# A change to a kernel

A Trainium2 kernel in raw Bass. Each change is traced through the code before it is run; then its result is given, and at the end why.

## The inputs

From the reference program:

~~~python
D_MODEL = 1024
BATCH = 1
SEQ = 2048
DEPTH = 2
DEC_BATCH = 8
DEC_SEQ = 8
PAST_LEN = 16384
PAGE_SIZE = 128
N_PAIRS = DEPTH // 2
GLA_HEADS = 4
GLA_DK = D_MODEL // 16
GLA_DV = D_MODEL // 8
GLA_RANK = 16
GLA_TAU = 16.0
RET_HEADS = 4
RET_DK = D_MODEL // 16
RET_DV = D_MODEL // 8
AB_CHUNK = 64
ROPE_BASE = 10000.0
GDN_HEADS = 8
GDN_DK = D_MODEL // 8
GDN_DV = D_MODEL // 8
CONV_W = 4
CONV_CH = GDN_HEADS * (2 * GDN_DK + GDN_DV)
GDN_CHUNK = 64
EPS = 1e-6
kernel_name = "hybrid_gla_retnet_gdn_adaln_step"
F32 = jnp.float32
_drawn_inputs = setup_inputs
def setup_inputs(seed: int = 0) -> dict:
    key = jax.random.key(seed)
    ks = jax.random.split(key, 24)
    nrm = jax.random.normal
    n_ab = 2 * GLA_HEADS * GLA_DK + 2 * GLA_HEADS * GLA_DV + GLA_RANK + 2 * RET_HEADS * RET_DK + 2 * RET_HEADS * RET_DV
    w_ab = GLA_HEADS * GLA_DV + RET_HEADS * RET_DV
    n_c = CONV_CH + GDN_HEADS * GDN_DV + 2 * GDN_HEADS
    w_c = GDN_HEADS * GDN_DV
    dt = jnp.exp(jax.random.uniform(ks[20], (N_PAIRS, GDN_HEADS), minval=np.log(1e-3), maxval=np.log(1e-1)))
    return {
        "x_prompt": nrm(ks[0], (BATCH, SEQ, D_MODEL), F32),
        "x_sample": nrm(ks[1], (DEC_BATCH, DEC_SEQ, D_MODEL), F32),
        "state_gla": 0.1 * nrm(ks[2], (N_PAIRS, DEC_BATCH, GLA_HEADS, GLA_DK, GLA_DV), F32),
        "state_ret": 0.1 * nrm(ks[3], (N_PAIRS, DEC_BATCH, RET_HEADS, RET_DK, RET_DV), F32),
        "state_delta": 0.1 * nrm(ks[4], (N_PAIRS, DEC_BATCH, GDN_HEADS, GDN_DK, GDN_DV), F32),
        "state_conv": nrm(ks[5], (N_PAIRS, DEC_BATCH, CONV_W - 1, CONV_CH), F32),
        "c_prompt": nrm(ks[6], (BATCH, D_MODEL), F32),
        "c_sample": nrm(ks[7], (DEC_BATCH, D_MODEL), F32),
        "w_ada": nrm(ks[8], (DEPTH, D_MODEL, 3 * D_MODEL), F32) * D_MODEL ** -0.5,
        "b_ada": 0.02 * nrm(ks[9], (DEPTH, 3 * D_MODEL), F32),
        "g_pre": 1.0 + 0.02 * nrm(ks[10], (DEPTH, D_MODEL), F32),
        "g_post": 1.0 + 0.02 * nrm(ks[11], (DEPTH, D_MODEL), F32),
        "w_in_ab": nrm(ks[12], (N_PAIRS, D_MODEL, n_ab), F32) * D_MODEL ** -0.5,
        "w_gla_gate_up": nrm(ks[13], (N_PAIRS, GLA_RANK, GLA_HEADS * GLA_DK), F32) * GLA_RANK ** -0.5,
        "b_gla_gate": 0.1 * nrm(ks[14], (N_PAIRS, GLA_HEADS * GLA_DK), F32),
        "g_norm_gla": 1.0 + 0.02 * nrm(ks[15], (N_PAIRS, GLA_DV), F32),
        "g_norm_ret": 1.0 + 0.02 * nrm(ks[16], (N_PAIRS, RET_DV), F32),
        "w_out_ab": nrm(ks[17], (N_PAIRS, w_ab, D_MODEL), F32) * w_ab ** -0.5,
        "w_in_c": nrm(ks[18], (N_PAIRS, D_MODEL, n_c), F32) * D_MODEL ** -0.5,
        "conv_c": nrm(ks[19], (N_PAIRS, CONV_W, CONV_CH), F32) * CONV_W ** -0.5,
        "a_log_c": jnp.log(jax.random.uniform(ks[21], (N_PAIRS, GDN_HEADS), minval=1.0, maxval=16.0)),
        "dt_bias_c": dt + jnp.log(-jnp.expm1(-dt)),
        "g_norm_c": 1.0 + 0.02 * nrm(ks[22], (N_PAIRS, GDN_DV), F32),
        "w_out_c": nrm(ks[23], (N_PAIRS, w_c, D_MODEL), F32) * w_c ** -0.5,
    }
def setup_inputs(seed=0):
    import zlib
    import numpy as np
    out = dict(_drawn_inputs(seed))
    spreads = {}
    factors = {'g_post': 3.959, 'g_norm_gla': 5.89, 'g_norm_ret': 5.768, 'g_norm_c': 7.105}
    for name, (base, spread) in spreads.items():
        noise = np.random.default_rng([zlib.crc32(name.encode()), seed]).standard_normal(out[name].shape)
        drawn = base * np.exp(spread * noise) if base else spread * noise
        out[name] = __import__('jax').numpy.asarray(drawn.astype(out[name].dtype))
    for name, factor in factors.items():
        out[name] = (out[name] * factor).astype(out[name].dtype)
    return out
~~~

## The kernel

This version passes the check below. Parts that the changes do not touch are left out, as marked.

~~~python
from contextlib import ExitStack
import numpy as np
import concourse.bass as bass
from concourse import mybir
F32 = mybir.dt.float32
BF16, F16 = mybir.dt.bfloat16, mybir.dt.float16
ALU = mybir.AluOpType
ACT = mybir.ActivationFunctionType
P = 128
D = 1024
KT = D // P
BLK = 512
TPB = BLK // P
# ... lines 14 to 22 left out
N_AB, N_C = 3088, 4112
CONV = 4
NCH = 24
# ... lines 26 to 75 left out
TABLE = {}
# ... lines 77 to 83 left out
class Phase:
    def __init__(self, nc, name):
        self.nc, self.name, self.sems = nc, name, []
        self.stack = ExitStack()
    def sb(self, name, shape, dt=F32):
        return self.stack.enter_context(self.nc.sbuf_tensor(f"{self.name}_{name}", shape, dt))
    def banks(self, names):
        return [self.stack.enter_context(self.nc.psum_tensor(f"{self.name}_{n}", [P, 512], F32)) for n in names]
    def sem(self, name):
        s = self.nc.alloc_semaphore(f"{self.name}_{name}")
# ... lines 94 to 101 left out
class Steps:
    def __init__(self, eng, sem):
        self.eng, self.sem, self.k, self.base = eng, sem, 0, 0
    def turn(self, base):
        self.base, self.k = base, 0
    def link(self, ins, tick=None):
        ins.then_inc(self.sem, 1)
        self.k += 1
        self.eng.wait_ge(self.sem, self.base + self.k)
        if tick:
            self.eng.sem_inc(tick, 1)
    def close(self, per_turn):
        assert self.k == per_turn, (self.k, per_turn)
def wait(eng, sem, value):
    if not (isinstance(value, int) and value <= 0):
        eng.wait_ge(sem, value)
def wait_apart(eng, sem, value, tick):
    wait(eng, sem, value)
    eng.sem_inc(tick, 1)
def load_tables(eng, sem, dst, names, table_d):
    at = 0
    for c0, w in runs(names):
        eng.dma_start(dst[:, at:at + w], table_d[:, c0:c0 + w]).then_inc(sem, 16)
        at += w
def runs(names):
    out = []
    for n in names:
        c0, w = TABLE[n]
        if out and sum(out[-1]) == c0:
            out[-1] = (out[-1][0], out[-1][1] + w)
        else:
            out.append((c0, w))
    return out
def table_views(dst, names):
    at, out = 0, {}
    for n in names:
        w = TABLE[n][1]
        out[n] = dst[:, at:at + w]
        at += w
    return out
def width(names):
    return sum(TABLE[n][1] for n in names)
# ... lines 144 to 149 stand in the diff
        self.nc, self.layer, self.io, self.modT = nc, layer, io, modT
        self.w, self.mod, self.gpre, self.gpost, self.gp, self.gs, self.cT = w, mod, gpre, gpost, gp, gs, cT
        self.ident, self.sel, self.sel_s = ident, sel, sel_s
        self.psM, self.psT, self.psG, self.ring = psM, psT, psG, len(w)
        s = ph.sem
        self.w_in = [s(f"c_w_in{i}") for i in range(self.ring)]
        self.half_in = [[s(f"c_half_in{j}{e}") for e in range(2)] for j in range(3)] if self.ring == 4 else None
        self.small_in, self.mm, self.chain, self.mod_ready = s("c_small_in"), s("c_mm"), s("c_chain"), s("c_mod_ready")
        self.modtr, self.modT_ready, self.spread, self.gate_ready, self.out, self.even_turned = (
            s(n) for n in ("c_modtr", "c_modT_ready", "c_spread", "c_gate_ready", "c_out", "c_even_turned"))
# ... lines 160 to 163 left out
    def load(self, eng, n):
        if n >= self.ring:
            eng.wait_ge(self.mm, n - self.ring + 1)
        src = self.io["w_ada"][self.layer].rearrange("(k p) n -> p k n", p=P)[:, :, n * 512:(n + 1) * 512]
        eng.dma_start(self.w[n % self.ring], src).then_inc(self.w_in[n % self.ring], 16)
    def load_halves(self, eng, j):
        if 2 * j >= self.ring:
            eng.wait_ge(self.mm, 2 * j - self.ring + 2)
        src = self.io["w_ada"][self.layer].rearrange("(k p) n -> p k n", p=P)
        for e in range(2):
            ks = slice(e * KT // 2, (e + 1) * KT // 2)
            for n in (2 * j, 2 * j + 1):
                eng.dma_start(self.w[n % self.ring][:, ks, :], src[:, ks, n * 512:(n + 1) * 512]).then_inc(self.half_in[j][e], 16)
    def load_small(self, eng):
        l = self.layer
        for e in range(2):
            bias = self.io["b_ada"][l:l + 1, :].rearrange("o (j e n) -> o j e n", j=3, e=2)[:, :, e, :]
            eng.dma_start(self.mod[self.rows(e)].rearrange("c (j n) -> c j n", j=3), bias.to_broadcast([C9, 3, 512])).then_inc(self.small_in, 16)
            for dst, src in ((self.gpre, "g_pre"), (self.gpost, "g_post")):
                eng.dma_start(dst[self.rows(e)], self.io[src][l:l + 1, e * 512:(e + 1) * 512].to_broadcast([C9, 512])).then_inc(self.small_in, 16)
# ... lines 184 to 187 left out
        before = [i for i in range(j) if self.psM[i] is self.psM[j]]
# ... lines 189 to 226 left out
    def spread_gates(self, pe, js=range(4)):
        pe.wait_ge(self.mod_ready, 6)
        for j in js:
# ... lines 230 to 232 left out
            if before:
                pe.wait_ge(self.gate_ready, before[-1] + 1)
            sel, n = (self.sel, P) if j < 2 else (self.sel_s, NS)
            self.nc.tensor.matmul(self.psG[j][0:n, :], sel[self.rows(j), :], self.part(4 + j % 2), start=True, stop=True).then_inc(self.spread, 1)
    def gates(self, act, js=range(4)):
        for j in js:
            act.wait_ge(self.spread, j + 1)
            dst, rows = (self.gp, P) if j < 2 else (self.gs, NS)
            act.activation(dst[:, (j % 2) * 512:(j % 2 + 1) * 512], self.psG[j][0:rows, :], ACT.Copy).then_inc(self.gate_ready, 1)
    def store(self, sp):
        sp.wait_ge(self.gate_ready, 2)
        sp.dma_start(self.io["gate_p"][self.layer], self.gp).then_inc(self.out, 16)
        sp.wait_ge(self.gate_ready, 4)
        sp.dma_start(self.io["gate_s"][self.layer], self.gs).then_inc(self.out, 16)
class Prep:
    def __init__(self, nc, ph, layer, x_prompt, x_sample, modT, ident, nt, pst, keep, room=None):
# ... lines 249 to 256 left out
        self.rs = ph.sb("rstd", [P, 2])
# ... lines 258 to 265 left out
        self.hi_done, self.lo_done = s("h_hi"), s("h_lo")
        self.half_set, self.tick = s("half_set"), s("tick")
    def at(self, b):
        return self.rooms[b] if b >= 2 and b == len(self.rooms) - 1 else self.rooms[b % 2]
    def load(self, sp, t, par, n):
        src = self.xp[bass.ts(t, P), :] if n == P else self.xs
        sp.dma_start(self.x[par][0:n, :], src).then_inc(self.x_in[par], 16)
# ... lines 273 to 294 left out
    def rstd(self, pool, t, par, n):
        wait_apart(pool, self.sq, t + 1, self.tick)
        pool.tensor_scalar(self.ms[0:n, par:par + 1], self.ss[0:n, par:par + 1], 1.0 / D, EPS, ALU.mult, ALU.add).then_inc(self.msd, 1)
        pool.wait_ge(self.msd, t + 1)
        pool.tensor_tensor(self.rs[0:n, par:par + 1], self.ms[0:n, par:par + 1], self.mhalf[0:n, :], ALU.pow).then_inc(self.rsd, 1)
# ... lines 300 to 312 left out
        dst = self.room[:, 0:4, t * P:(t + 1) * P]
# ... lines 314 to 316 left out
        dst = self.room[:, 4:8, t * P:(t + 1) * P]
        dve.tensor_copy(dst, self.pst[1][:].rearrange("p (k n) -> p k n", n=P)).then_inc(self.hf_v, 1)
    def first_low(self, act, modT_ready, m_a, m_v, hi):
        m, raw, h = self.modT, self.room, self.at(0)
# ... lines 321 to 336 left out
    def first_high(self, dve, modT_ready, m_v, hi, lo_p, lo_v):
        m, raw, h = self.modT, self.room, self.at(0)
# ... lines 339 to 345 left out
        for k in (1, 3, 5, 7):
# ... lines 347 to 349 left out
            dve.tensor_tensor(h[1][:, k, :], raw[:, k, :], h[0][:, k, :], ALU.subtract).then_inc(lo_v, 1)
        dve.wait_ge(lo_v, KT // 2)
        dve.wait_ge(lo_p, KT // 2)
        dve.sem_inc(self.lo_done, TPB)
        dve.sem_inc(self.h_ready, 1)
    def first_rest(self, pool, hi, lo_p):
        h = self.at(0)
        for k in (0, 2, 4, 6):
            pool.wait_ge(hi, k + 1)
            pool.tensor_tensor(h[1][:, k, :], self.room[:, k, :], h[0][:, k, :], ALU.subtract).then_inc(lo_p, 1)
    def first_tiles_done(self, eng):
        for sem in (self.sq, self.msd, self.rsd, self.xnd, self.tr, self.hf_a, self.hf_v, self.hi_done, self.lo_done):
            eng.sem_inc(sem, TPB)
        eng.sem_inc(self.h_ready, 1)
        for sem in self.x_in:
            eng.sem_inc(sem, 16 * TPB // 2)
    def modulate_low(self, act, t):
        act.wait_ge(self.tr, t + 1)
        wait(act, self.lo_done, t)
# ... lines 369 to 373 left out
    def modulate_high(self, dve, t):
        dve.wait_ge(self.tr, t + 1)
        wait(dve, self.lo_done, t)
# ... lines 377 to 381 left out
    def modulate_sample(self, dve, chain, t):
        dve.wait_ge(self.tr, t + 1)
        wait(dve, self.lo_done, t)
# ... lines 385 to 394 left out
    def split_hi(self, act, t, low, col, n, room):
# ... lines 396 to 398 left out
        act.activation(room[0][:, :, col:col + n], self.hf[:, :, 0:n], ACT.Copy).then_inc(self.hi_done, 1)
    def split_lo(self, pool, t, col, n, room):
        pool.wait_ge(self.hi_done, t + 1)
        pool.tensor_tensor(room[1][:, :, col:col + n], self.hf[:, :, 0:n], room[0][:, :, col:col + n], ALU.subtract
                           ).then_inc(self.lo_done, 1)
class Weights:
    def __init__(self, nc, ph, src, units, slots, stage=None, place=None):
        self.src, self.units, self.slots = src.rearrange("(k p) n -> p k n", p=P), units, slots
        if place is None:
            self.w = [ph.sb("w_hi", [P, KT, src.shape[1]], F16), ph.sb("w_lo", [P, KT, src.shape[1]], F16)]
        self.place = place or (lambda e, c0, m: self.w[e][:, :, c0:c0 + m])
        self.stage = stage or [ph.sb(f"stage{i}", [P, KT, P]) for i in range(slots)]
        self.stage_in = [ph.sem(f"stage_in{i}") for i in range(slots)]
        self.hi_done, self.lo_done = ph.sem("w_hi"), ph.sem("w_lo")
    def load(self, eng, u):
        if u < len(self.units):
            c0, m = self.units[u]
            wait(eng, self.lo_done, u - self.slots + 1)
            eng.dma_start(self.stage[u % self.slots][:, :, 0:m], self.src[:, :, c0:c0 + m]).then_inc(self.stage_in[u % self.slots], 16)
    def hi(self, act, u, load=True):
        if load:
            self.load(act, u + self.slots - 1)
        if u < len(self.units):
            c0, m = self.units[u]
            act.wait_ge(self.stage_in[u % self.slots], 16 * (u // self.slots + 1))
            act.activation(self.place(0, c0, m), self.stage[u % self.slots][:, :, 0:m], ACT.Copy).then_inc(self.hi_done, 1)
    def lo(self, eng, u):
        if u < len(self.units):
            c0, m = self.units[u]
            eng.wait_ge(self.hi_done, u + 1)
            eng.tensor_tensor(self.place(1, c0, m), self.stage[u % self.slots][:, :, 0:m], self.place(0, c0, m),
                              ALU.subtract).then_inc(self.lo_done, 1)
class RowWeights:
    def __init__(self, ph, src, keep, stage, free):
        self.src, self.stage, self.free = src, stage, free
        room = keep[:].bitcast(F16).rearrange("p (u e n) -> p u e n", u=KT, e=2)
        self.w = [room[:, :, e, :] for e in range(2)]
        self.stage_in = [ph.sem(f"row_in{i}") for i in range(2)]
        self.hi_done, self.lo_done = ph.sem("row_hi"), ph.sem("row_lo")
    def at(self, u):
        return (u + KT // 2) % KT
    def load(self, eng, u):
        if u < KT:
            wait(eng, self.lo_done, u - 1)
            eng.dma_start(self.stage[u % 2], self.src[self.at(u) * P:(self.at(u) + 1) * P, :]).then_inc(self.stage_in[u % 2], 16)
    def hi(self, act, u):
        act.wait_ge(*self.free[u // 4])
        self.load(act, u + 1)
        act.wait_ge(self.stage_in[u % 2], 16 * (u // 2 + 1))
        act.activation(self.w[0][:, self.at(u), :], self.stage[u % 2], ACT.Copy).then_inc(self.hi_done, 1)
    def lo(self, pool, u):
        pool.wait_ge(self.hi_done, u + 1)
        pool.tensor_tensor(self.w[1][:, self.at(u), :], self.stage[u % 2], self.w[0][:, self.at(u), :], ALU.subtract).then_inc(self.lo_done, 1)
def halves(room):
    k = room.shape[1]
# ... lines 454 to 459 stand in the diff
        for i, (a, b) in enumerate(PASSES):
            last = nc.tensor.matmul(dst, lhs(a, k), rhs(b, k), start=(k == 0 and i == 0), stop=(k == KT - 1 and i == len(PASSES) - 1))
    return last
def phase_in_ab(nc, io, modT, seq):
    io["raw"], io["keep"] = ExitStack(), ExitStack()
    raw_next = io["raw_next"] = io["raw"].enter_context(nc.sbuf_tensor("raw_next", [P, KT, BLK], F32))
    first_names = ["sel", "sel_s", "ident"]
    tab0 = io["raw"].enter_context(nc.sbuf_tensor("tab0", [P, width(first_names)], F32))
    io["keep32"] = io["keep"].enter_context(nc.sbuf_tensor("keep32", [P, 8 * D], F32))
    ph = Phase(nc, "inab")
    nb, nt = seq // BLK, seq // P
# ... lines 471 to 477 left out
    pre_in = ph.sem("pre_in")
    wgu, wgu_zero = ph.sb("wgu", [P, 2 * P]), ph.sem("wgu_zero")
# ... lines 480 to 494 left out
    psM = ph.banks(["m0", "m1"])
    tab_in, first_in, small_in, out = ph.sem("tab_in"), ph.sem("first_in"), ph.sem("small_in"), ph.sem("out")
    UNITS = [(1536, 16)] + [(c0 + i * P, P) for c0 in (0, 1552, 512, 2064, 1024, 2576) for i in range(4)]
    TOKCOL = (512, 2064, 1024, 2576)
    w_chan = [ph.sb("wc_hi", [P, KT, 2 * 512 + 16], F16), ph.sb("wc_lo", [P, KT, 2 * 512 + 16], F16)]
    w_room = ph.sb("wt", [P, 2 * 4 * KT * 256])
    w_tok = [w_room[:, e * 8192:(e + 1) * 8192].bitcast(F16).rearrange("p (i k n) -> p i k n", i=4, k=KT) for e in range(2)]
    def chan_at(c0):
        return 16 + c0 if c0 < 512 else (0 if c0 == 1536 else 528 + c0 - 1552)
    def place(e, c0, m):
        for i, t0 in enumerate(TOKCOL):
            if t0 <= c0 < t0 + 512:
                return w_tok[e][:, i, :, c0 - t0:c0 - t0 + m]
        return w_chan[e][:, :, chan_at(c0):chan_at(c0) + m]
    weights = Weights(nc, ph, io["w_in_ab"], UNITS, 2, place=place)
    cs_in = ph.sem("cs_in")
    mm, evac = ph.sem("mm"), ph.sem("evac")
    gate_l, centred, decays = ph.sem("gate_l"), ph.sem("centred"), ph.sem("decays")
    u_done, r_done, u_free, r_free = ph.sem("u_done"), ph.sem("r_done"), ph.sem("u_free"), ph.sem("r_free")
    vz_out = [ph.sem(f"vz_out{n}") for n in range(4)]
    act_chain, dve_chain = ph.sem("act_chain"), ph.sem("dve_chain")
    prep = Prep(nc, ph, 0, io["x_prompt"], io["x_sample"], modT, tv["ident"], nt, pst, io["keep32"], raw_next)
    prep.rooms += [None] * (nb - 2) + [[y[:, e, BLK // 2:BLK].bitcast(dt).rearrange("p (k n) -> p k n", k=KT)
                                        for e, dt in enumerate((BF16, F16))]]
# ... lines 519 to 524 stand in the diff
    vz_flat, r_flat, rs_flat = (a[:].rearrange("p i n -> p (i n)") for a in (vz, r, rs))
    c9, c_silu = vz_flat[0:C9, 0:D], vz_flat[0:C9, D:2 * D]
# ... lines 527 to 529 left out
    cond = Cond(nc, ph, 0, io, modT, ring, w_room[:, 12288:12288 + 1536], w_room[:, 15360:15360 + 512], r_flat[:, 0:512],
                r_flat[:, D:2 * D], rs_flat[0:NS, 0:D], cT, tv["ident"], tv["sel"], tv["sel_s"],
                (psM[0], psM[1], psM[0]), bank[3], (psM[1], psM[0], psM[1], psM[0]))
    block = ph.block()
    GATES = {1: (0, 1), 3: (2, 3)}
    def order(n):
        return (*range(11), *range(15, 15 + (4 * TPB if n == BLK else 2)))
    TURN = (4, 10, 18, 24)
    SQUARE, LOW, HI = (1, 7, 15, 20), (5, 15, 19, 25), (8, 17, 22, 28)
    HI_S = 16
# ... lines 540 to 545 stand in the diff
        if g < 5:
            return (g - 1) * P, P, g
        return 1552 + (g - 7) * P, P, g - 2
    @block.sync
    def _(sp):
# ... lines 551 to 563 left out
        for t in range(2):
            sp.wait_ge(prep.tr, t + 1)
            prep.load(sp, t + 4, t, P)
# ... lines 567 to 571 left out
        for n in range(4):
            sp.sem_inc(vz_out[n], 16)
# ... lines 574 to 579 stand in the diff
                if tc < len(next_loads):
                    t, par, rows = next_loads[tc]
                    if rows:
# ... lines 583 to 588 stand in the diff
            if n == BLK:
                sp.dma_start(io["dec0"][:, bass.ds(b * TPB, TPB), :], dec[:]).then_inc(out, 16)
            else:
                sp.dma_start(io["dec0_s"], dec_s[:]).then_inc(out, 16)
            if n == BLK:
# ... lines 594 to 599 stand in the diff
            if n == NS:
                for j in range(2):
# ... lines 602 to 609 left out
            for j in range(4 * tiles):
                i, tc = divmod(j, tiles)
                sp.wait_ge(evac, RING + b * G + 11 + j + 1)
# ... lines 613 to 628 stand in the diff
        sp.wait_ge(mm, G * nb)
        for i in range(4):
            sp.wait_ge(vz_out[i], 16 + 16 * TPB)
        sp.dma_start(pre[0].rearrange("p (g n) -> p g n", g=8), io["qk0"][:, :, 0:P].rearrange("g p n -> p g n")).then_inc(pre_in, 16)
        sp.dma_start(pre[1], io["v0"][0:P, :]).then_inc(pre_in, 16)
        sp.dma_start(pre[2], io["z0"][0:P, :]).then_inc(pre_in, 16)
# ... lines 635 to 640 stand in the diff
    @block.gpsimd
    def _(pool):
# ... lines 643 to 645 left out
        for t in range(TPB):
            prep.rstd(pool, t, t % 2, P)
        pool.wait_ge(cond.mm, 4)
        for u in (0, 1):
            weights.lo(pool, u)
        prep.first_rest(pool, first_hi, first_lo_p)
        for u in range(2, AHEAD):
            weights.lo(pool, u)
        for g in order(BLK):
            for tc in range(TPB):
                if g == SQUARE[tc]:
                    prep.rstd(pool, TPB + tc, tc % 2, P)
                if g == HI[tc]:
                    prep.split_lo(pool, TPB + tc, tc * P, P, prep.at(1))
# ... lines 660 to 668 stand in the diff
            rows_out.lo(pool, u)
    @block.scalar
    def _(act):
# ... lines 672 to 674 left out
        act.activation(cT[:], bank[3][:, 0:KT * C9].rearrange("p (k c) -> p k c", c=C9), ACT.Copy).then_inc(cT_ready, 1)
# ... lines 676 to 683 left out
        weights.load(act, 0)
        weights.load(act, 1)
        weights.hi(act, 0, False)
        weights.hi(act, 1, False)
        weights.load(act, 2)
# ... lines 689 to 697 left out
        def groups(b, n, next_square, first=False, rows_at={}):
            chain.turn(2 * b)
            for q, g in enumerate(order(n)):
                src = bank[q % RING]
                act.wait_ge(mm, b * G + q + 1)
                if g == 0:
                    wait(act, centred, b)
                    wait(act, decays, b)
                    act.activation(glr[:, 0:n], src[:, 0:n], ACT.Copy).then_inc(evac, 1)
                elif g < 5:
                    if g == 1:
                        act.wait_ge(u_free, b + 1)
                    act.activation(u[:, g - 1, 0:n], src[:, 0:n], ACT.Copy).then_inc(evac, 1)
                elif g < 7:
                    act.activation(y[:, g - 5, 0:n], src[:, 0:n], ACT.Identity, bias=bgu[:, g - 5:g - 4]).then_inc(evac, 1)
                elif g < 11:
                    if g == 7:
                        act.wait_ge(r_free, b + 1)
                    act.activation(r[:, g - 7, 0:n], src[:, 0:n], ACT.Copy).then_inc(evac, 1)
                else:
                    j = g - 15
                    act.wait_ge(vz_out[j % 4], 16 * (b * TPB + j // 4 + 1))
                    act.activation(vz[:, j % 4, :], src[:], ACT.Copy if j < (2 * TPB if n == BLK else 1) else ACT.Silu).then_inc(evac, 1)
# ... lines 721 to 736 left out
                for tc, (t, rows) in enumerate(next_square):
                    if g == SQUARE[tc]:
# ... lines 739 to 741 left out
                    if g == (HI[tc] if rows == P else HI_S):
                        if rows == NS:
                            act.wait_ge(decays, b + 1)
                        prep.split_hi(act, t, t + 1 if rows == P else nt, tc * P, rows, prep.at(b + 1))
                if first:
                    for i in unit_at.get(g, ()):
# ... lines 748 to 753 stand in the diff
        def next_half(b, tc):
            return 2 * b + tc // 2
# ... lines 756 to 761 stand in the diff
    @block.vector
    def _(dve):
# ... lines 764 to 777 left out
        for g in range(2):
            for t in range(TPB):
                dve.tensor_copy(dec[:, t, 2 + g:3 + g], tv["retd"][:, g:g + 1])
# ... lines 781 to 786 stand in the diff
                if tc < len(next_tiles):
                    t, rows = next_tiles[tc]
                    prep.norm(dve, t, tc % 2, rows)
            def high(tc):
                if tc < len(next_tiles):
                    if next_tiles[tc][1] == P:
# ... lines 793 to 799 stand in the diff
            for g in range(2):
                scan = dve.tensor_tensor_scan(l[:, g, 0:n], reset, y[:, g, 0:n], 0.0, ALU.mult, ALU.add)
            chain.link(scan)
            if n == BLK:
                l8 = l[:].rearrange("p g (t n) -> p (g t) n", n=P)
                y8 = y[:].rearrange("p g (t n) -> p (g t) n", n=P)
                dve.tensor_tensor(y8, l8, bc(l8[:, :, P // 2 - 1:P // 2], [P, 2 * TPB, P]), ALU.subtract).then_inc(centred, 1)
            else:
# ... lines 808 to 820 stand in the diff
                other = part ^ 1
# ... lines 822 to 831 stand in the diff
                    rg = r[:, g, :].rearrange("p (t n) -> p t n", n=P)
                    last = dve.tensor_tensor(rg, rg, bc(d4[:, g:g + 1, :], [P, TPB, P]), ALU.mult)
# ... lines 834 to 845 stand in the diff
    def _(pe):
        pe.wait_ge(first_in, 16 * len(runs(first_names)))
# ... lines 848 to 861 left out
        def need(unit):
            if unit not in seen:
                seen.add(unit)
                pe.wait_ge(weights.lo_done, unit + 1)
# ... lines 866 to 868 left out
        def groups(b, n, next_tiles, first=False):
            if not first:
                pe.wait_ge(prep.lo_done, min(TPB * (b + 1), nt + 1))
            h = prep.at(b)
            for q, g in enumerate(order(n)):
# ... lines 874 to 886 left out
                elif g < 5 or 7 <= g < 11:
                    c0, m, unit = chan(g)
                    need(unit)
                    at = chan_at(c0)
# ... lines 891 to 917 left out
class Finish:
    def __init__(self, nc, ph, banks, w_src, stage, dst_p, dst_s, w=None):
        self.nc, self.banks, self.dst_p, self.dst_s = nc, banks, dst_p, dst_s
        if w is None:
            self.weights = Weights(nc, ph, w_src, [(i * P, P) for i in range(D // P)], len(stage), stage)
        self.w = w or self.weights.w
        self.oT_hi, self.oT_lo = ph.sb("oT_hi", [P, H, P], BF16), ph.sb("oT_lo", [P, H, P], F16)
        self.junk = ph.sb("f_junk", [P, 2, 512], BF16)
        self.ss = ph.sb("f_ss", [P, 2])
        self.ms = ph.sb("f_ms", [P, 2])
        self.rs = ph.sb("f_rs", [P, 1])
        self.mhalf = ph.sb("f_mhalf", [P, H])
        self.y = ph.sb("f_y", [P, D])
        self.x = [ph.sb(f"f_x{i}", [P, D]) for i in range(2)]
        self.gate = ph.sb("f_gate", [P, D])
        s = ph.sem
        self.x_in = [s("x_in0"), s("x_in1")]
        self.yp, self.sq, self.ms1, self.ms2, self.rsd = s("projected"), s("y_square"), s("y_sum"), s("y_mean"), s("y_rstd")
        self.gated, self.done, self.out = s("y_gated"), s("x_done"), [s("x_out0"), s("x_out1")]
        self.half_set, self.tick = s("half_set"), s("tick")
    def load(self, sp, src_p, src_s, t, par, n):
        src = src_p[bass.ts(t, P), :] if n == P else src_s
        sp.dma_start(self.x[par][0:n, :], src).then_inc(self.x_in[par], 16)
    def store(self, sp, t, par, n):
        sp.wait_ge(self.done, t + 1)
        dst = self.dst_p[bass.ts(t, P), :] if n == P else self.dst_s
# ... lines 944 to 958 left out
    def rstd(self, pool, t, n):
        pool.wait_ge(self.sq, 2 * t + 2)
        pool.tensor_tensor(self.ms[0:n, 0:1], self.ss[0:n, 0:1], self.ss[0:n, 1:2], ALU.add).then_inc(self.ms1, 1)
        wait_apart(pool, self.ms1, t + 1, self.tick)
        pool.tensor_scalar(self.ms[0:n, 1:2], self.ms[0:n, 0:1], 1.0 / D, EPS, ALU.mult, ALU.add).then_inc(self.ms2, 1)
        pool.wait_ge(self.ms2, t + 1)
        wait(pool, self.gated, t)
        pool.tensor_tensor(self.rs[0:n, :], self.ms[0:n, 1:2], self.mhalf[0:n, 0:1], ALU.pow).then_inc(self.rsd, 1)
# ... lines 967 to 1019 left out
class Early:
    def __init__(self, nc, ph, src, raw, x, xn, banks, mhalf, ident, modT, modT_ready):
        self.nc, self.src, self.raw, self.x, self.xn, self.banks = nc, src, raw, x, xn, banks
        self.mhalf, self.ident, self.m, self.modT_ready = mhalf, ident, modT, modT_ready
        self.h = halves(raw)
        self.tmp = [a[:, i * BLK:(i + 1) * BLK] for a in (xn, x) for i in range(2)]
        self.ss, self.ms, self.rs = (ph.sb(f"e_{n}", [P, TPB]) for n in ("ss", "ms", "rs"))
        s = ph.sem
        self.x_in, self.sq, self.msd, self.rsd, self.xnd, self.tr, self.done, self.tick = (
            s(f"e_{n}") for n in ("x_in", "square", "mean", "rstd", "normed", "turned", "raw", "tick"))
        self.m_a, self.m_v, self.hi, self.lo_p, self.lo_v = (s(f"e_{n}") for n in ("m_a", "m_v", "hi", "lo_p", "lo_v"))
    def load(self, eng, t):
        wait(eng, self.xnd, t)
        eng.dma_start(self.x, self.src[t * P:(t + 1) * P, :]).then_inc(self.x_in, 16)
# ... lines 1034 to 1037 left out
    def rstd(self, pool, t):
        wait_apart(pool, self.sq, t + 1, self.tick)
        pool.tensor_scalar(self.ms[:, t:t + 1], self.ss[:, t:t + 1], 1.0 / D, EPS, ALU.mult, ALU.add).then_inc(self.msd, 1)
        pool.wait_ge(self.msd, t + 1)
        pool.tensor_tensor(self.rs[:, t:t + 1], self.ms[:, t:t + 1], self.mhalf, ALU.pow).then_inc(self.rsd, 1)
    def norm(self, act, t):
        act.wait_ge(self.rsd, t + 1)
        act.activation(self.xn, self.x, ACT.Copy, scale=self.rs[:, t:t + 1]).then_inc(self.xnd, 1)
# ... lines 1046 to 1089 left out
def phase_mix_ab(nc, io, seq):
    stage_next = io["stage_next"] = io["keep"].enter_context(nc.sbuf_tensor("stage_next", [P, KT, 512], F32))
    ph = Phase(nc, "mixab")
# ... lines 1093 to 1141 left out
    cond = Cond(nc, ph, 1, io, io["modT"], [a[:] for a in ring], mod[:], gpre, gpost, qk[1][:].rearrange("p g n -> p (g n)"),
                z[1][0:NS].rearrange("p h d -> p (h d)"), cT, tv["ident"], tv["sel"], tv["sel_s"],
                (kv1, y0, y1), o_even, (o_odd, y0, y1, o_even))
# ... lines 1145 to 1149 left out
    def state_rows(name, pair, sample):
        kind, h0 = (("gla", 2 * pair) if pair < 2 else ("ret", 2 * pair - 4))
# ... lines 1152 to 1166 left out
    def _(sp):
# ... lines 1168 to 1206 left out
        for unit, stage in enumerate(stages):
# ... lines 1208 to 1222 left out
    def _(pool):
# ... lines 1224 to 1229 left out
        def rstd(t, n):
            wait_apart(pool, var_ready, t + 1, fin.tick)
            pool.tensor_scalar(mse[0:n, :], msq[0:n, :], EPS, None, ALU.add).then_inc(mean_eps, 1)
            pool.wait_ge(mean_eps, t + 1)
            wait(pool, on_ready, t)
            pool.tensor_tensor(rs[0:n, :], mse[0:n, :], fin.mhalf[0:n, :], ALU.pow).then_inc(rs_ready, 1)
# ... lines 1236 to 1250 left out
    def _(act):
# ... lines 1252 to 1305 left out
    def _(dve):
# ... lines 1307 to 1399 left out
        src = lambda h: head(obank, h)[0:NS]
# ... lines 1401 to 1426 left out
    def _(pe):
# ... lines 1428 to 1507 left out
        dst = lambda e, p: obank[e][0:NS, p * P:(p + 1) * P]
# ... lines 1509 to 1550 left out
def phase_in_c(nc, io, modT, seq):
    ph = Phase(nc, "inc")
    nb, nt = seq // BLK, seq // P
# ... lines 1554 to 1556 left out
    UNITS = [(i * P, min(P, N_C - i * P)) for i in range((N_C + P - 1) // P)]
    stages, rows = in_c_stages(io["stage_next"])
    weights = Weights(nc, ph, io["w_in_c"], UNITS, 2, stages)
# ... lines 1560 to 1586 left out
    ab_ready, ut_ready, us_ready, s_conv, s_silu, sz_ready, g_ready, s_out = (s(n) for n in (
        "ab_ready", "ut_ready", "us_ready", "s_conv", "s_silu", "sz_ready", "g_ready", "s_out"))
    beta_ready, sp_ready, b_exp, brow_ready = s("beta_ready"), s("sp_ready"), s("b_exp"), s("brow_ready")
    prep = Prep(nc, ph, 1, io["x1"], io["x1_s"], modT, tv["ident"], nt, pst, io["keep32"], io["raw_next"])
# ... lines 1591 to 1596 left out
    TURN, SQUARE, LOW, HI = (5, 11, 17, 23), (1, 7, 13, 19), (6, 12, 18, 24), (9, 15, 21, 27)
# ... lines 1598 to 1617 left out
    def _(sp):
# ... lines 1619 to 1661 left out
        for j in range(3):
            sp.wait_ge(ut_ready, j + 1)
            for half in range(2):
                c0 = (2 * j + half) * 512
# ... lines 1666 to 1685 left out
    def _(pool):
# ... lines 1687 to 1707 left out
    def _(act):
# ... lines 1709 to 1807 left out
    def _(dve):
# ... lines 1809 to 1876 left out
    def _(pe):
# ... lines 1878 to 1896 left out
        def groups(b, next_tiles, final=False):
# ... lines 1898 to 1902 left out
            for g, label in enumerate(ORDER):
# ... lines 1904 to 1908 left out
                elif label < NCH + 2 * TPB:
                    i, tc = divmod(label - NCH, TPB)
                    need((NCH + 3, NCH + 7)[i])
                    c0 = NCH * P + i * 512
# ... lines 1913 to 1945 left out
        def pair(dst, c0, ks=range(KT)):
# ... lines 1947 to 1984 left out
def phase_mix_c(nc, io, seq):
    ph = Phase(nc, "mixc")
# ... lines 1987 to 2040 left out
    s_in, s_out, rq_eps, rq_ready, kq_ready, rt_mm, ekl_ready, s_decayed, kseq_ready, room_clear, again_in = (s(n) for n in (
# ... lines 2042 to 2045 left out
    UNITS = D // P
    GRP, KEY_GRP = (0, 1), (1, 0)
    HALF = (slice(0, HB), slice(HB, P))
    BOTH, LOW = (0, 1), (0,)
# ... lines 2050 to 2071 left out
    def _(sp):
# ... lines 2073 to 2138 left out
    def _(pool):
# ... lines 2140 to 2261 left out
    def _(act):
# ... lines 2263 to 2395 left out
    def _(dve):
# ... lines 2397 to 2599 left out
    def _(pe):
# ... lines 2601 to 2865 left out
    feed, io = {}, {}
    for n, a in arrays.items():
        feed[f"in_{n}"] = np.ascontiguousarray(a)
        io[n] = nc.dram_tensor(f"in_{n}", a.shape, F32, kind="ExternalInput").ap()
# ... lines 2870 to 2875 left out
        io[n] = nc.dram_tensor(f"out_{n}", shape, F32, kind="ExternalOutput").ap()
# ... lines 2877 to 2880 left out
        io[n] = nc.dram_tensor(f"tmp_{n}", shape, F32, kind="Internal").ap()
# ... lines 2882 to 2884 left out
~~~

## The check

Each version is built for the chip and then run in the instruction-level simulator with its race detector on. The run must end, and the outputs must be finite and agree with the reference within bounds. A version can fail by a data race, a semaphore race, a deadlock, NaN or inf, wrong values, a read of memory that it has not written, or a refusal by the build. The simulator fills memory that was never written with NaN and refuses most reads of bytes that still belong to an earlier tile.

## Change 1, to the kernel above

~~~diff
--- before.py
+++ after.py
@@ -144,6 +144,7 @@
 def phase_ada(nc, io, modT):
     io["modT"] = modT
     io["cT"] = nc.dram_tensor("tmp_cT", (P, KT * C9), F32, kind="Internal").ap()
+    io["w7"] = nc.dram_tensor("tmp_w7", (PAIR_UNITS, 7, P, 4, 2, P), F16, kind="Internal").ap()
 class Cond:
     CH = 6
     def __init__(self, nc, ph, layer, io, modT, w, mod, gpre, gpost, gp, gs, cT, ident, sel, sel_s, psM, psT, psG):
@@ -454,6 +455,76 @@
     flat = room[:].rearrange("p k n -> p (k n)")
     return [flat.bitcast(dt).rearrange("p (k e n) -> p k e n", e=2, k=k)[:, :, e] for e, dt in enumerate((BF16, F16))]
 PASSES = ((0, 0), (0, 1), (1, 0))
+A_OF = {1: 0, 4: 1, 2: 2, 5: 3, 6: 4, 7: 5, 3: 6}
+B_OF = {1: 0, 2: 1, 3: 2, 5: 3, 6: 4, 7: 5, 4: 6}
+PAIR_UNITS = 16
+PAIR_STEPS = 4 * PAIR_UNITS
+def pair_columns(u):
+    return 1024 * (u // 4) + P * (u % 4)
+class PairWeights:
+    def __init__(self, nc, ph, src, dst, raw, s_out, banks):
+        self.src, self.dst, self.raw, self.s_out, self.banks = src, dst, raw, s_out, banks
+        self.a_out = ph.sb("a_out", [P, 3, 2, P], F16)
+        s = ph.sem
+        self.raw_in = [s(f"w7_raw_in{i}") for i in range(2)]
+        self.s_stored = [s(f"w7_s_stored{i}") for i in range(2)]
+        self.a_stored, self.s1_done, self.s2_done, self.s_done = s("w7_a_stored"), s("w7_s1"), s("w7_s2"), s("w7_s")
+        self.a_hi, self.s_hi, self.a_lo, self.s_lo = s("w7_a_hi"), s("w7_s_hi"), s("w7_a_lo"), s("w7_s_lo")
+    def load(self, eng, n):
+        u, k = divmod(n, 4)
+        for e in range(2):
+            r0, c0 = (4 * e + k) * P, pair_columns(u)
+            src = self.src[r0:r0 + P, c0 // 1024 * 1024:c0 // 1024 * 1024 + 1024].rearrange("p (i x) -> p i x", i=2)
+            x0 = c0 % 1024
+            eng.dma_start(self.raw[n % 2][:, 256 * e:256 * e + 256].rearrange("p (i x) -> p i x", i=2), src[:, :, x0:x0 + P]
+                          ).then_inc(self.raw_in[n % 2], 16)
+    def next(self, sp, n):
+        u, k = divmod(n, 4)
+        sp.wait_ge(self.a_lo, n + 1)
+        sp.dma_start(self.dst[u, 0:3, :, k].rearrange("m p e x -> p m e x"), self.a_out[:]).then_inc(self.a_stored, 16)
+        if n + 2 < PAIR_STEPS:
+            sp.wait_ge(self.s_done, n + 1)
+            self.load(sp, n + 2)
+        if n >= 1:
+            self.store_s(sp, n - 1)
+    def store_s(self, sp, n):
+        u, k = divmod(n, 4)
+        sp.wait_ge(self.s_lo, n + 1)
+        sp.dma_start(self.dst[u, 3:7, :, k].rearrange("m p e x -> p m e x"), self.s_out[n % 2]).then_inc(self.s_stored[n % 2], 16)
+    def sums(self, dve, n):
+        r, b = self.raw[n % 2], self.banks[n % 2]
+        a21, a11, a22, a12 = (r[:, i * P:(i + 1) * P] for i in range(4))
+        s1, s2, s3, s4 = (b[:, i * P:(i + 1) * P] for i in range(4))
+        dve.wait_ge(self.raw_in[n % 2], 32 * (n // 2 + 1))
+        wait(dve, self.s_hi, n - 1)
+        wait(dve, self.s_lo, n - 1)
+        dve.tensor_tensor(s1, a21, a22, ALU.add).then_inc(self.s1_done, 1)
+        dve.tensor_tensor(s3, a11, a21, ALU.subtract)
+        dve.wait_ge(self.s1_done, n + 1)
+        dve.tensor_tensor(s2, s1, a11, ALU.subtract).then_inc(self.s2_done, 1)
+        dve.wait_ge(self.s2_done, n + 1)
+        dve.tensor_tensor(s4, a12, s2, ALU.subtract).then_inc(self.s_done, 1)
+    def sums_lo(self, dve, n):
+        dve.wait_ge(self.s_hi, n + 1)
+        out = self.s_out[n % 2]
+        dve.tensor_tensor(out[:, :, 1, :], self.banks[n % 2][:].rearrange("p (m x) -> p m x", m=4), out[:, :, 0, :], ALU.subtract
+                          ).then_inc(self.s_lo, 1)
+    def hi(self, act, n):
+        act.wait_ge(self.raw_in[n % 2], 32 * (n // 2 + 1))
+        wait(act, self.a_stored, 16 * n)
+        act.activation(self.a_out[:, :, 0, :], self.raw[n % 2][:, P:4 * P].rearrange("p (m x) -> p m x", m=3), ACT.Copy).then_inc(self.a_hi, 1)
+        act.wait_ge(self.s_done, n + 1)
+        wait(act, self.s_stored[n % 2], 16 * (n // 2))
+        act.activation(self.s_out[n % 2][:, :, 0, :], self.banks[n % 2][:].rearrange("p (m x) -> p m x", m=4), ACT.Copy).then_inc(self.s_hi, 1)
+    def lo(self, pool, n):
+        pool.wait_ge(self.a_hi, n + 1)
+        pool.tensor_tensor(self.a_out[:, :, 1, :], self.raw[n % 2][:, P:4 * P].rearrange("p (m x) -> p m x", m=3), self.a_out[:, :, 0, :],
+                           ALU.subtract).then_inc(self.a_lo, 1)
+    def room_free(self, eng):
+        eng.wait_ge(self.a_lo, PAIR_STEPS)
+        eng.wait_ge(self.s_done, PAIR_STEPS)
+        for i in range(2):
+            eng.wait_ge(self.s_stored[i], 16 * PAIR_STEPS // 2)
 def product(nc, dst, lhs, rhs, before=lambda k: None):
     for k in range(KT):
         before(k)
@@ -519,6 +590,9 @@
     rows_out = RowWeights(ph, io["w_out_ab"], io["keep32"], [a[:].rearrange("p k n -> p (k n)") for a in weights.stage],
                           ((mm, G * (nb - 1)), (prep.lo_done, nt + 1)))
     io["rows_out"] = rows_out.w
+    stage_flat = [a[:].rearrange("p k n -> p (k n)") for a in weights.stage]
+    w7 = PairWeights(nc, ph, io["w_in_c"], io["w7"], [stage_flat[0][:, i * 512:(i + 1) * 512] for i in range(2)],
+                     [stage_flat[1][:, i * 512:(i + 1) * 512].bitcast(F16).rearrange("p (m e x) -> p m e x", m=4, e=2) for i in range(2)], psM)
     c_in, silu, ctr, cT_ready = ph.sem("c_in"), ph.sem("silu"), ph.sem("ctr"), ph.sem("cT_ready")
     m_a, m_v, first_hi, first_lo_p, first_lo_v = (ph.sem(n) for n in ("m_a", "m_v", "first_hi", "first_lo_p", "first_lo_v"))
     cT = ph.sb("cT", [P, KT, C9])
@@ -540,6 +614,12 @@
     AHEAD = TPB
     slots = [g for g in order(BLK) for _ in range(2 if g in (2, 8) else 1) if not 5 <= g < 7]
     unit_at = {g: [AHEAD + i for i, s in enumerate(slots) if s == g] for g in slots}
+    W7_TWICE = (16, 18, 20, 22, 24, 26, 28)
+    w7_slots = [g for g in order(BLK) for _ in range(2 if g in W7_TWICE else 1) if not 5 <= g < 7]
+    W7_BLOCK = len(w7_slots)
+    def w7_at(b, g):
+        return [(b - 1) * W7_BLOCK + i for i, s in enumerate(w7_slots) if s == g] if 1 <= b <= 2 else []
+    assert 2 * W7_BLOCK == PAIR_STEPS
     def chan(g):
         if g == 0:
             return 1536, 16, 0
@@ -574,6 +654,10 @@
         cond.store(sp)
         sp.wait_ge(cond.out, 48)
         sp.sem_inc(r_free, 1)
+        def w7_next(b, *gs_):
+            for g in gs_:
+                for step in w7_at(b, g):
+                    w7.next(sp, step)
         def outputs(b, n, tiles, next_loads):
             cols = bass.ds(b * BLK, n)
             def next_x(tc):
@@ -583,6 +667,7 @@
                         sp.wait_ge(prep.xnd, t - 1)
                         prep.load(sp, t, par, rows)
             next_x(0)
+            w7_next(b, 0, 1, 2, 3, 4, 7, 8)
             sp.wait_ge(u_done, b + 1)
             sp.dma_start(io["qk0"][0:2, :, cols].rearrange("g p n -> p g n"), u[:, 0:2, 0:n]).then_inc(out, 16)
             sp.dma_start(io["qk0"][4:6, :, cols].rearrange("g p n -> p g n"), u[:, 2:4, 0:n]).then_inc(out, 16)
@@ -594,6 +679,7 @@
                 sp.wait_ge(out, 80 * b + 48)
                 sp.sem_inc(u_free, 1)
             next_x(1)
+            w7_next(b, 9, 10)
             sp.wait_ge(r_done, b + 1)
             sp.dma_start(io["qk0"][2:4, :, cols].rearrange("g p n -> p g n"), r[:, 0:2, 0:n]).then_inc(out, 16)
             sp.dma_start(io["qk0"][6:8, :, cols].rearrange("g p n -> p g n"), r[:, 2:4, 0:n]).then_inc(out, 16)
@@ -613,16 +699,22 @@
                 dst = io["v0" if i < 2 else "z0"]
                 sp.dma_start(dst[bass.ds(b * BLK + tc * P, P), (i % 2) * 512:(i % 2 + 1) * 512],
                              vz[:, j % 4, :]).then_inc(vz_out[j % 4], 16)
+                w7_next(b, 15 + j)
                 if j == 4:
                     next_x(3)
         def rot_load(b, n):
             sp.wait_ge(r_done, b)
             sp.dma_start(cs[:, :, 0:n], io["rot"][:, :, bass.ds(b * BLK, n)]).then_inc(cs_in, 16)
-        with sp.Fori(0, nb - 2) as b:
+        for b in range(nb - 2):
             outputs(b, BLK, TPB, [(4 * b + 6 + tc, tc % 2, P) for tc in range(4)])
             rot_load(b + 1, BLK)
+            if b == 0:
+                sp.wait_ge(weights.lo_done, len(UNITS))
+                for step in range(2):
+                    w7.load(sp, step)
         b = nb - 2
         outputs(b, BLK, TPB, [(4 * b + 6 + tc, tc % 2, (P, P, NS, 0)[tc]) for tc in range(4)])
+        w7.store_s(sp, PAIR_STEPS - 1)
         rot_load(b + 1, BLK)
         outputs(nb - 1, BLK, TPB, [])
         rot_load(nb, NS)
@@ -635,6 +727,9 @@
         sp.dma_start(pre[3], io["dec0"][:, 0, :]).then_inc(pre_in, 16)
         outputs(nb, NS, 1, [])
         sp.wait_ge(pre_in, 64)
+        sp.wait_ge(w7.a_stored, 16 * PAIR_STEPS)
+        for i in range(2):
+            sp.wait_ge(w7.s_stored[i], 16 * PAIR_STEPS // 2)
         for i in range(4):
             sp.wait_ge(vz_out[i], 16 + 16 * nt + (32 if i < 2 else 0))
         sp.wait_ge(out, 80 * (nb + 1))
@@ -660,9 +755,14 @@
             for i in unit_at.get(g, ()):
                 weights.lo(pool, i)
         for b in range(1, nb - 1):
-            for tc in range(TPB):
-                prep.rstd(pool, TPB * b + TPB + tc, tc % 2, P)
-                prep.split_lo(pool, TPB * b + TPB + tc, tc * P, P, prep.at(b + 1))
+            for g in order(BLK):
+                for tc in range(TPB):
+                    if g == SQUARE[tc]:
+                        prep.rstd(pool, TPB * b + TPB + tc, tc % 2, P)
+                    if g == HI[tc]:
+                        prep.split_lo(pool, TPB * b + TPB + tc, tc * P, P, prep.at(b + 1))
+                for step in w7_at(b, g):
+                    w7.lo(pool, step)
         prep.rstd(pool, nt, 0, NS)
         prep.split_lo(pool, nt, 0, NS, prep.at(nb))
         for u in range(KT):
@@ -748,6 +848,8 @@
                         weights.hi(act, i)
                 if first and g in GATES:
                     cond.gates(act, GATES[g])
+                for step in w7_at(b, g):
+                    w7.hi(act, step)
                 if g in rows_at:
                     rows_out.hi(act, rows_at[g])
             chain.close(2)
@@ -756,6 +858,7 @@
         groups(0, BLK, [(4 + tc, P) for tc in range(4)], True)
         for b in range(1, nb - 1):
             groups(b, BLK, [(4 * b + 4 + tc, P) for tc in range(4)])
+        w7.room_free(act)
         rows_out.load(act, 0)
         groups(nb - 1, BLK, [(nt, NS)], rows_at={**dict(zip(range(16, 30, 2), range(7))), 30: 7})
         groups(nb, NS, [])
@@ -781,6 +884,12 @@
                 dve.tensor_copy(dec[:, t, 6 + g:7 + g], tv["retd"][:, g:g + 1])
             dve.tensor_copy(dec_s[:, 2 + g, :], bc(tv["retd_s"][:, g:g + 1], [P, NSEQ]))
         chain = Steps(dve, dve_chain)
+        def w7_sums(b, *gs_):
+            for g in gs_:
+                for step in w7_at(b, g):
+                    if step >= 1:
+                        w7.sums_lo(dve, step - 1)
+                    w7.sums(dve, step)
         def work(b, n, next_tiles):
             chain.turn(5 * b if n == BLK else 5 * b + 1)
             def nx(tc):
@@ -793,7 +902,9 @@
                         prep.modulate_high(dve, next_tiles[tc][0])
                     else:
                         prep.modulate_sample(dve, chain, nt)
+            w7_sums(b, 0)
             nx(0)
+            w7_sums(b, 1, 2, 3, 4)
             dve.wait_ge(gate_l, b + 1)
             chain.link(dve.scalar_tensor_tensor(y[:, :, 0:n], y[:, :, 0:n], 0.0, l[:, :, 0:n], ALU.min, ALU.subtract))
             reset = tv["reset"] if n == BLK else tv["reset_s"]
@@ -808,13 +919,16 @@
                 dve.tensor_copy(y[:, :, 0:n], l[:, :, 0:n]).then_inc(centred, 1)
             high(0)
             nx(1)
+            w7_sums(b, 7, 8)
             dve.wait_ge(decays, b + 1)
             dve.scalar_tensor_tensor(u[:, 0:2, 0:n], u[:, 0:2, 0:n], DKA ** -0.5, eq[:, :, 0:n], ALU.mult, ALU.mult)
             if n == BLK:
                 last = eq.rearrange("p g (t n) -> p g t n", n=P)[:, :, :, P - 1]
                 dve.tensor_copy(dec[:, :, 4:6].rearrange("p t g -> p g t"), last)
             dve.tensor_tensor(u[:, 2:4, 0:n], u[:, 2:4, 0:n], ek[:, :, 0:n], ALU.mult).then_inc(u_done, 1)
+            w7_sums(b, 9)
             high(1)
+            w7_sums(b, 10)
             dve.wait_ge(evac, RING + b * G + 11)
             dve.wait_ge(u_done, b + 1)
             for part in range(4):
@@ -822,10 +936,12 @@
                 last = dve.tensor_copy(rs[part * 32:(part + 1) * 32, :, 0:n], r[other * 32:(other + 1) * 32, :, 0:n])
             chain.link(last)
             nx(2)
+            w7_sums(b, 15)
             dve.wait_ge(cs_in, 16 * (b + 1))
             dve.tensor_tensor(r[:, :, 0:n], r[:, :, 0:n], bc(cs[:, 0:1, 0:n], [P, 4, n]), ALU.mult)
             chain.link(dve.tensor_tensor(rs[:, :, 0:n], rs[:, :, 0:n], bc(cs[:, 1:2, 0:n], [P, 4, n]), ALU.mult))
             chain.link(dve.tensor_tensor(r[:, :, 0:n], r[:, :, 0:n], rs[:, :, 0:n], ALU.add))
+            w7_sums(b, 16)
             if n == BLK:
                 d4 = tv["dec"].rearrange("p (g n) -> p g n", n=P)
                 for g in range(4):
@@ -834,12 +950,18 @@
                 last.then_inc(r_done, 1)
             else:
                 dve.tensor_tensor(r[:, :, 0:n], r[:, :, 0:n], tv["dec_s"].rearrange("p (g n) -> p g n", n=NS), ALU.mult).then_inc(r_done, 1)
+            w7_sums(b, 17, 18)
             high(2)
+            w7_sums(b, 19)
             nx(3)
+            w7_sums(b, 20, 21, 22, 23, 24)
             high(3)
+            w7_sums(b, 25, 26, 27, 28, 29, 30)
             chain.close(6 if len(next_tiles) == 1 else 5)
-        with dve.Fori(0, nb - 1) as b:
+        dve.wait_ge(cond.gate_ready, 4)
+        for b in range(nb - 1):
             work(b, BLK, [(4 * b + 4 + tc, P) for tc in range(4)])
+        w7.sums_lo(dve, PAIR_STEPS - 1)
         work(nb - 1, BLK, [(nt, NS)])
         work(nb, NS, [])
     @block.tensor
~~~

### Trace

1. The diff, hunk by hunk.
 - `phase_ada`: internal DRAM tensor `w7`, `(16, 7, P, 4, 2, P)` F16.
 - `PairWeights`: SBUF `a_out` and 12 semaphores; methods for SP (`load`, `next`, `store_s`), DVE (`sums`, `sums_lo`), ACT (`hi`) and Pool (`lo`).
 - `w7` instance: `raw` is stage 0 in two halves, `s_out` is stage 1 in two halves, banks are `psM`.
 - `W7_TWICE`, `w7_slots`, `w7_at`: the step to group map.
 - SP: `w7_next` calls in `outputs`, a static loop, the first two loads in block 0, a last `store_s`, closing waits.
 - Pool: blocks 1 and 2 run by group, with `w7.lo`.
 - ACT: `w7.hi` per group, `room_free` before `rows_out.load`.
 - DVE: `w7_sums` inside `work`, a wait on `cond.gate_ready`, a static loop.

2. Step numbers. `order(BLK)` is 0..10 and 15..30, 27 groups. Dropping 5 and 6 leaves 25, and seven doubled groups make 32, so `assert 2 * W7_BLOCK == PAIR_STEPS` holds with 64. With seq 2048, nb is 4, and `w7_at` is non-empty for b = 1 and 2. In block 1: groups 0-4 are steps 0-4; 7, 8, 9, 10 are steps 5, 6, 7, 8; 15 is step 9; 16 is steps 10 and 11; 17 is 12; 18 is 13 and 14; 29 is 30; 30 is 31. Block 2 adds 32.

3. Sizes and operands. A stage is 1024 fp32 per partition. A raw half is 512 fp32, four 128-column pieces; an `s_out` half is 512 fp32 viewed as 1024 F16, which is 4·2·128. A bank is 512 fp32, four sums. `s1` reads two SBUF tensors; `s2` and `s4` each read one PSUM and one SBUF tensor. The Trainium skill (PSUM) allows a VectorE instruction one tensor input from PSUM, and fp32 writes meet its write rule. `lo` on Pool reads only `raw` and `a_out`, both SBUF. These operands are legal.

4. Stage reuse: could the raw loads overwrite weight units still in use? SP runs `sp.wait_ge(weights.lo_done, len(UNITS))`, so all 25 units have been read by `lo`, and `lo` follows `hi`. At the other end, `room_free` waits for `a_lo` 64, `s_done` 64 and `s_stored` 512 each, before `rows_out.load(act, 0)`. That covers readers and stores of both stages.

5. Banks: does DVE overwrite a sum that ACT reads? `sums(n)` waits `s_hi` ≥ n-1, so step n-2, the last user of the bank, has been copied; `sums_lo(n-2)` is covered by `s_lo` ≥ n-1. ACT reads bank n only after `s_done` n+1, and DVE comes back to it only after `s_hi`. The conditioning gates share `psM`; `dve.wait_ge(cond.gate_ready, 4)` puts DVE's first new write behind ACT's last gate read. No unordered pair appears here.

6. Does that gate wait stall block 0? ACT executes gates at g = 1 and 3. Its printed waits up to there are `mm`, `u_free`, `spread` and weight staging, none of them fed by `work(0)`; the conditioning on PE and the lines around it are partly left out. Nothing printed makes a cycle.

7. Semaphore counts. Each load is two DMAs, 32 on `raw_in[n % 2]`; the waits ask 32·(n//2+1). The next load on that semaphore follows `a_lo` n+1 and `s_done` n+1, so both waiters have passed. `a_stored` and each `s_stored` have one store in flight per waited value. These counts agree.

8. Who feeds `raw` for step n? For n ≥ 2 only `next(n-2)` does: `if n + 2 < PAIR_STEPS: ... self.load(sp, n + 2)`. So step 9 is loaded by `next(7)`, step 10 by `next(8)`, step 11 by `next(9)`. The place of each `next` in SP's order then limits DVE.

9. First trips, b = 1. SP loaded steps 0 and 1 at the end of block 0. DVE does `sums(0)`, then `nx(0)`; SP's `next_x(0)` waits `xnd`, which that norm raises, and then `next(0)`..`next(6)` load steps 2..8. ACT `hi(0)` waits `s_done` 1, already served; Pool's `lo(0)` precedes its g = 1 `rstd`. At g = 7 ACT's square and Pool's `rstd` come ahead of step 5, so `nx(1)` can finish. The decays are produced by ACT on left-out lines. SP then takes `u_done`, runs `w7_next(b, 9, 10)`, that is `next(7)` and `next(8)`, loading steps 9 and 10.

10. Middle of block 1: is step 11 loaded in time? After `w7_next(b, 9, 10)` SP's next line is `sp.wait_ge(r_done, b + 1)`, here 2. `next(9)` sits at `w7_next(b, 15 + j)` with j = 0, below that wait. DVE's order in `work(1)` is: `w7_sums(b, 15)` (step 9); the two rotary multiplies and the add; `w7_sums(b, 16)` (steps 10 and 11); then the `d4` multiplies and `last.then_inc(r_done, 1)`.

11. Run it. `sums(10)` has its data from `next(8)`. `sums_lo(10)` waits `s_hi` 11, from ACT `hi(10)` at g = 16, which is available. `sums(11)` executes `dve.wait_ge(self.raw_in[1], 32 * (11 // 2 + 1))`, which is 192. Odd steps 1, 3, 5, 7 and 9 have raised `raw_in[1]` to 160. The missing 32 comes from `load(11)` in `next(9)`, behind SP's `r_done` ≥ 2. The second `r_done` increment is DVE's, behind `sums(11)`.

12. Can another increment open it? `r_done` has one printed increment per `work`, in either branch, and `rot_load(b + 1)` waiting `r_done` b+1 fits a plain count of finished blocks. `work(0)` raised it to 1. `load` is called only from `next` and from the two initial steps, both on SP, whose queue is in program order. The two engines therefore hold each other, whatever the timing. ACT then also stops in `hi(11)`, first at `raw_in[1]`.

13. Remaining places. `room_free` asks only for block 2 work, so by itself it makes no cycle. Step 32's raw comes from `next(30)` at g = 29 of block 1, ahead of need. `a_out` adds 1536 bytes per partition; the total cannot be formed from the printed lines.

14. Forecast: bank, stage and count checks close, and the build should accept the operands. The certain fault is the cycle in block 1: DVE waits in `sums(11)` for a load that SP issues only after `r_done`, and DVE raises `r_done` only after `sums(11)`. It is met on every schedule, before any output is complete.

Verdict before the run: it deadlocks (chance of passing: 4 in 100).

### Result

The version deadlocked.

~~~text
DeadlockException: Deadlock detected!
simulate(): machine quiescent with 49 timeline(s) still parked — deadlock:
  core 0 I-1523: parked on SemWait { wait: SyncWait { sync_type: semaphore, id: 152, ant_name: Some("inab_w7_a_stored"), wait_mode: sem_ge_imm, wait_value: Some(160), wait_reg: None }, receive_overhead_ns: 8 }
  core 0 I-228: parked on SemWait { wait: SyncWait { sync_type: semaphore, id: 117, ant_name: Some("inab_r_done"), wait_mode: sem_ge_imm, wait_value: Some(2), wait_reg: None }, receive_overhead_ns: 0 }
  core 0 I-2532: parked on SemWait { wait: SyncWait { sync_type: semaphore, id: 157, ant_name: Some("inab_w7_s_hi"), wait_mode: sem_ge_imm, wait_value: Some(11), wait_reg: None }, receive_overhead_ns: 7 }
  core 0 I-4528: parked on SemWait { wait: SyncWait { sync_type: semaphore, id: 112, ant_name: Some("inab_evac"), wait_mode: sem_ge_imm, wait_value: Some(45), wait_reg: None }, receive_overhead_ns: 29 }
[cut]
~~~

## Trying a fix

Steps 10 to 12 found this cycle: `inab_r_done` 2 is SP's wait. It closes one wait before step 11 put it: `hi(10)` needs `a_stored` 160 from `next(9)`, so `sums_lo(10)` parks at `s_hi` 11. The `evac` 45 wait is likely PE's. The message is cut.

~~~diff
--- before.py
+++ after.py
@@ -942,5 +942,4 @@
             chain.link(dve.tensor_tensor(rs[:, :, 0:n], rs[:, :, 0:n], bc(cs[:, 1:2, 0:n], [P, 4, n]), ALU.mult))
             chain.link(dve.tensor_tensor(r[:, :, 0:n], r[:, :, 0:n], rs[:, :, 0:n], ALU.add))
-            w7_sums(b, 16)
             if n == BLK:
                 d4 = tv["dec"].rearrange("p (g n) -> p g n", n=P)
@@ -951,5 +950,5 @@
             else:
                 dve.tensor_tensor(r[:, :, 0:n], r[:, :, 0:n], tv["dec_s"].rearrange("p (g n) -> p g n", n=NS), ALU.mult).then_inc(r_done, 1)
-            w7_sums(b, 17, 18)
+            w7_sums(b, 16, 17, 18)
             high(2)
             w7_sums(b, 19)
~~~

Before `r_done` DVE now runs only step 9, whose raw comes from `next(7)`, ahead of SP's wait. After it, `next(9)` feeds `hi(10)` and `sums(11)`. Later doubled groups get their `next` as soon as the group's `evac` is counted, and `next_x(3)` finds `nx(3)` ahead of steps 16 and 17. No count or space changes. The left-out waits, and a race hidden behind the deadlock, remain the risk. Chance of passing: 84 in 100.

The patched version passed the check.

The run confirms that moving group 16's sums behind the `r_done` increment cures the deadlock; the patched version was not run on a chip. Nothing of the change is undone: group 16's steps, 10 and 11 in block 1, only lose their place ahead of the `d4` multiplies. "DVE now runs only step 9" is false: block 1 runs steps 0 to 9 there. The `evac` reading was a guess at left-out lines.

## Why change 1 failed

The rule comes from the code: what an engine must do before it raises a signal may not need work that another engine's program puts behind the wait for that signal. That holds for a freed buffer as for a load. Before the change, DVE's printed way to `r_done` needed nothing that SP issues after that wait.

A chip would hang too (not run): no timing enters the cycle, and the Trainium skill on debugging hangs lists unsatisfiable semaphore waits as a cause.

The trace in hindsight. The verdict was right, though the parked link was misnamed. Steps 10 and 12 decided it: `next(9)` behind SP's `r_done` wait, with group 16's sums ahead of that increment.

Step 11, "from ACT `hi(10)` at g = 16, which is available", is false: nine stores give `a_stored` 144, one short of what `hi(10)` asks. Step 12's "ACT then also stops in `hi(11)`" is false as well: ACT stops in `hi(10)`. Its "The two engines therefore hold each other" leaves out ACT, the third engine in the cycle that parked. Step 14, "DVE waits in `sums(11)`", is false: DVE parks earlier, in `sums_lo(10)`.

The `raw_in[1]` shortage, 160 against 192, is counted rightly and would have blocked DVE next. The patched version does not have it, since `next(9)` no longer waits for anything behind `sums(11)`. Steps 6 and 9 rested partly on left-out lines; the parked values in block 1 show that block 0 did not stall.

To carry over. When a pipelined helper is threaded into several engines' programs, place each step against the existing waits on every engine, and check the buffer-free wait (here `a_stored` for the single `a_out`) as well as the data load, because either can sit behind a signal that an engine held by it, directly or through another engine, still has to raise.
